# A change to a kernel

A Trainium2 kernel in raw Bass. Each change is traced through the code before it is run; then its result is given, and at the end why.

## The inputs

From the reference program:

~~~python
D_MODEL = 1024
BATCH = 1
SEQ = 512
DEPTH = 2
HEAD_DIM = 64
N_RET = 6
N_NSA = 6
N_KV = 2
HPG = N_NSA // N_KV
N_GM = 4
GM_DIM = 64
RET_W = N_RET * HEAD_DIM
NSA_W = N_NSA * HEAD_DIM
GM_W = N_GM * GM_DIM
MIX_W = RET_W + NSA_W + GM_W
RET_CHUNK = 128
CMP_LEN = 32
CMP_STRIDE = 16
SEL_BLOCK = 64
N_SEL = 16
WINDOW = 512
Q_BLOCK = 128
GM_CHUNK = 128
N_BUCKETS = 32
MAX_DISTANCE = 128
ROPE_THETA = 10000.0
D_FF = -(-8 * D_MODEL // (3 * 256)) * 256
SPLIT_SIZES = (RET_W, RET_W, RET_W, RET_W, NSA_W, 3 * 2 * N_KV * HEAD_DIM, 3 * N_NSA, 2 * GM_W)
IN_W = sum(SPLIT_SIZES)
EPS = 1e-6
BIG = 1e9
NEG = -1e30
GRID_W = 64
CTX_LEN = 256
N_MIXERS = 2
N_DN_LAYERS = (DEPTH + N_MIXERS - 1) // N_MIXERS
N_DA_LAYERS = DEPTH // N_MIXERS
DN_HEADS = 8
DN_DK = 128
DN_DV = 128
DN_CONV = 5
DN_CHUNK = 64
DA_HEADS = 8
DA_DIM = 64
DA_QBLOCK = 128
ROPE_BASE = 10000.0
FFN_HIDDEN = -(-(8 * D_MODEL) // (3 * 256)) * 256
DEEPNORM_ALPHA = (2.0 * DEPTH) ** 0.25
LN_EPS = 1e-5
def setup_inputs(seed=0):
    out = dict(first_inputs(seed))
    for name, value in second_inputs(seed + 1).items():
        if name != "x":
            out[name + "_2"] = value
    return out
def setup_inputs(seed=0):
    import zlib
    import numpy as np
    out = dict(_drawn_inputs(seed))
    spreads = {}
    factors = {'nsa_q_gain': 8.0,
     'nsa_k_gain': 8.0,
     'gm_b': 6.254,
     'ffn_norm': 2.891,
     'ada_b_2': 6.155,
     'dn_norm_g_2': 31.318,
     'da_lambda_2': 4.493,
     'da_subln_g_2': 30.404,
     'rel_bias': 2.91}
    for name, (base, spread) in spreads.items():
        noise = np.random.default_rng([zlib.crc32(name.encode()), seed]).standard_normal(out[name].shape)
        drawn = base * np.exp(spread * noise) if base else spread * noise
        out[name] = jnp.asarray(drawn.astype(out[name].dtype))
    for name, factor in factors.items():
        out[name] = (out[name] * factor).astype(out[name].dtype)
    return out
~~~

## The kernel

This version passes the check below. Parts that the changes do not touch are left out, as marked.

~~~python
import math
import numpy as np
import concourse.bass as bass
from concourse import mybir
from concourse.alu_op_type import AluOpType as ALU
F32 = mybir.dt.float32
F32R = mybir.dt.float32r
ACT = mybir.ActivationFunctionType
AX = mybir.AxisListType
P = 128
EPS = 1e-6
D = 1024
# ... lines 13 to 41 left out
                  ("w2k", 256), ("w2v", 64), ("ws", 512), ("gm_b", 4)):
    SM[_name] = (_at, _n)
    _at += _n
N_SM = _at
C1 = {}
_at = 0
for _name, _n in (("decay", 3072), ("cos", 512), ("sin", 512), ("causal", 128),
                  ("blk", 128), ("flip", 128), ("valid", 1)):
    C1[_name] = (_at, _n)
    _at += _n
N_C1 = _at
def table(*parts):
    out, at = {}, 0
    for name, n in parts:
        out[name] = (at, n)
        at += n
    return out, at
C2, N_C2 = table(("tri", 256), ("gmask", 256), ("imask", 256), ("b16", 64), ("corner16", 64), ("eye", 64), ("zero_eye", 64), ("norm_g", 128),
                  ("ln", 48))
DN, N_DN = table(("conv", 60), ("alog", 8), ("dt", 8))
N_WAB = 2 * 16
C3, N_C3 = table(("subln_column", 1))
C0 = {"ident": (0, 128), "ones": (128, 128)}
N_C0 = 256
def t5_bucket(dist):
    n = np.maximum(dist, 0)
    nf = np.maximum(n, 1).astype(np.float32)
    large = 16 + (np.log(nf / np.float32(16)) / np.float32(math.log(8)) * np.float32(16)).astype(np.int32)
    return np.where(n < 16, n, np.minimum(large, 31))
class Arena:
    def __init__(self, tensor, start, end):
        self.tensor, self.at, self.end = tensor, start, end
    def take(self, *shape):
        n = int(np.prod(shape))
        start, self.at = self.at, self.at + n
        assert self.at <= self.end, (self.at, self.end)
        v = self.tensor[:, start:start + n]
        if len(shape) == 2:
            v = v.rearrange("p (a b) -> p a b", b=shape[1])
        elif len(shape) == 3:
            v = v.rearrange("p (a b c) -> p a b c", b=shape[1], c=shape[2])
        return v
class Chained:
    def __init__(self, eng, sem):
        self.eng, self.sem, self.n = eng, sem, 0
    def link(self, instruction):
        self.n += 1
        instruction.then_inc(self.sem, 1)
        self.eng.wait_ge(self.sem, self.n)
def cols(table, tile, name, *shape):
    at, n = table[name]
    v = tile[:, at:at + n]
    if len(shape) == 2:
        v = v.rearrange("p (a b) -> p a b", b=shape[1])
    return v
class Semaphores:
    def __init__(self, nc):
        sem = nc.alloc_semaphore
        self.sv_taken = sem("sv_taken")
        self.st_ps = sem("st_ps")
        self.vstd_ready = sem("vstd_ready")
        self.ov_summed = sem("ov_summed")
        self.osq_ready = sem("osq_ready")
        self.kn_ps = sem("kn_ps")
        self.vms_ready = sem("vms_ready")
        self.values_ready = sem("values_ready")
        self.hid_ps = sem("hid_ps")
        self.sv_ps = sem("sv_ps")
        self.kcv_ps = sem("kcv_ps")
        self.kn_std = sem("kn_std")
        self.kc_sq = sem("kc_sq")
        self.pt_ready_dve = sem("pt_ready_dve")
        self.v_ready = sem("v_ready")
        self.hid_ready = sem("hid_ready")
        self.st_ready = sem("st_ready")
        self.s_ready = sem("s_ready")
        self.ov_weighted = sem("ov_weighted")
        self.heads_ps = sem("heads_ps")
        self.heads_mixed = sem("heads_mixed")
        self.kb_ready = sem("kb_ready")
        self.o_taken = sem("o_taken")
        self.vsq_ready = sem("vsq_ready")
        self.p_ready = sem("p_ready")
        self.factor_ready = sem("factor_ready")
        self.s_ps = sem("s_ps")
        self.ov_taken = sem("ov_taken")
        self.pt_ps = sem("pt_ps")
        self.o_ps = sem("o_ps")
        self.combined_pool = sem("combined_pool")
        self.heads_copied = sem("heads_copied")
        self.mods_loaded = sem("mods_loaded")
        self.ov_ps = sem("ov_ps")
        self.ab_ps = sem("ab_ps")
        self.mods_ready = sem("mods_ready")
        self.ab_done = sem("ab_done")
        self.softplus_ready = sem("softplus_ready")
        self.prefix_ready = sem("prefix_ready")
        self.prefix_turned = sem("prefix_turned")
        self.convolved = sem("convolved")
        self.decay_ps = sem("decay_ps")
        self.neg_abs_ready = sem("neg_abs_ready")
        self.exps_ready = sem("exps_ready")
        self.pt_ready = sem("pt_ready")
        self.lam_exps_ready = sem("lam_exps_ready")
        self.lam_loaded = sem("lam_loaded")
        self.log_decay_ready = sem("log_decay_ready")
        self.qkv_silu = sem("qkv_silu")
        self.lam_sums_ready = sem("lam_sums_ready")
        self.nstd_ready = sem("nstd_ready")
        self.tok_taken = sem("tok_taken")
        self.sq_ready = sem("sq_ready")
        self.stat_done = sem("stat_done")
        self.combined = sem("combined")
        self.tok_done = sem("tok_done")
        self.head_normed = sem("head_normed")
        self.swap_landed = [sem(f"swap_landed{i}") for i in range(4)]
        self.head_sq_ready = sem("head_sq_ready")
        self.head_ms_ready = sem("head_ms_ready")
        self.gate_rows_loaded = sem("gate_rows_loaded")
        self.head_sq_summed = sem("head_sq_summed")
        self.head_std_ready = sem("head_std_ready")
        self.padding_ready = sem("padding_ready")
        self.pool_events = sem("pool_events")
        self.pe_events = sem("pe_events")
        self.act_events = sem("act_events")
        self.dve_events = sem("dve_events")
        self.loaded = sem("loaded")
        self.pe_chain = sem("pe_chain")
        self.dve_chain = sem("dve_chain")
        self.pool_chain = sem("pool_chain")
        self.act_chain = sem("act_chain")
        self.arrived = sem("arrived")
        self.mm_taken = sem("mm_taken")
        self.lo_ready = sem("lo_ready")
        self.piece_used = sem("piece_used")
        self.mm_done = sem("mm_done")
        self.x_hi_ready = sem("x_hi_ready")
        self.hs_ready = sem("hs_ready")
        self.tr_done = sem("tr_done")
        self.tr_taken_act = sem("tr_taken_act")
        self.x_lo_ready = sem("x_lo_ready")
        self.x_added = sem("x_added")
        self.stats_ready = sem("stats_ready")
        self.var_ready = sem("var_ready")
        self.dev_ready = sem("dev_ready")
        self.centred = sem("centred")
        self.head_scaled = sem("head_scaled")
        self.x_normed = sem("x_normed")
        self.centred_dve = sem("centred_dve")
        self.rows_loaded = sem("rows_loaded")
        self.silu_ready = sem("silu_ready")
        self.hid_taken = sem("hid_taken")
        self.gate_ps = sem("gate_ps")
        self.hs_used = sem("hs_used")
        self.last_inverse = sem("last_inverse")
        self.last_scaled = sem("last_scaled")
        self.last_shifted = sem("last_shifted")
        self.hs_hi_ready = sem("hs_hi_ready")
        self.std_ready = sem("std_ready")
        self.cond_ready = sem("cond_ready")
        self.ostd_ready = sem("ostd_ready")
        self.meansq_ready = sem("meansq_ready")
        self.squares_ready = sem("squares_ready")
        self.cond_padded = sem("cond_padded")
        self.cond_loaded = sem("cond_loaded")
        self.ng_turned = sem("ng_turned")
# ... lines 208 to 231 left out
        self.used_in = {
# ... lines 233 to 245 left out
            "da": span(self.p_ready, self.arrived),
# ... lines 247 to 269 left out
    S = Semaphores(nc)
    k.S = S
# ... lines 272 to 287 left out
    k.psum = nc.alloc_psum_tensor("psum", [P, 8, 512], F32)
    k.ps = k.psum[:, :, :]
# ... lines 290 to 297 left out
    tiles = Arena(xt_operands, 0, 2 * KT * SEQ).take(16, SEQ)
# ... lines 299 to 329 left out
    k.both = lambda nt: (k.xTh, k.xTl) if nt > NT1 else (k.x1h, k.x1l)
# ... lines 331 to 459 left out
    for _ in range(n):
# ... lines 461 to 467 left out
    dve, S = e.eng, k.S
# ... lines 469 to 508 left out
def no_pool(k, e, _=None):
    pass
def setup_act(k, e):
    act, S, T = e.eng, k.S, k.T
# ... lines 513 to 529 left out
    dve, S = e.eng, k.S
# ... lines 531 to 541 left out
    S = k.S
# ... lines 543 to 547 left out
    S = k.S
# ... lines 549 to 552 left out
    S = k.S
# ... lines 554 to 556 left out
    S = k.S
# ... lines 558 to 564 left out
    S = k.S
# ... lines 566 to 571 left out
    for i, (at, n) in enumerate(((0, 512), (512, 384))):
        last = pe.matmul(k.ps[:, flip_bank(h) + i, 0:n], flip, k.hankel[:, h, at:at + n], start=True, stop=True)
    last.then_inc(S.flip_ps, 1)
def flips_dve(k, dve, h):
    S = k.S
# ... lines 577 to 581 left out
        at = 415 - P * i
        ins = dve.tensor_copy(k.biasc[:, h, i, 0:N_CMP], flipped[:, at:at + 16 * (N_CMP - 1) + 1:16])
    ins.then_inc(S.flip_taken, 1)
class Turn:
# ... lines 586 to 591 left out
    def each(self):
        return [(n, kt, t0, slice(t0 * P, (t0 + m) * P)) for n, (kt, t0, m) in enumerate(self.jobs)]
class TurnPe:
    def __init__(self, k, pe, src, turn, released, source=None, made=None, made_from=0):
        self.k, self.pe, self.src, self.turn, self.released, self.n = k, pe, src, turn, released, 0
# ... lines 597 to 617 left out
def turn_scaled_act(k, e, dst, turn, scale=None, before={}):
    act, S = e.eng, k.S
# ... lines 620 to 625 left out
def turn_scaled_dve(k, e, dst, turn, scale=None, halfway=None, before={}):
    dve, S = e.eng, k.S
# ... lines 628 to 639 left out
def turn_shifted_act(k, e, dst, turn, scale, shift, before={}):
    act, S = e.eng, k.S
# ... lines 642 to 647 left out
def turn_shifted_dve(k, e, dst, turn, before={}):
    dve, S = e.eng, k.S
    def rest(n):
        _, kt, t0, span = turn.each()[n]
# ... lines 652 to 665 left out
    act, S = e.eng, k.S
# ... lines 667 to 676 left out
    dve, S = e.eng, k.S
# ... lines 678 to 684 left out
    act, S = e.eng, k.S
# ... lines 686 to 691 left out
def rms_dve(k, e, name, turn, before={}):
    dve, S = e.eng, k.S
# ... lines 694 to 697 left out
def in_t_pe(k, e, slot):
    pe, S = e.eng, k.S
# ... lines 700 to 704 left out
    turn = TurnPe(k, pe, k.hn, IN_TURN, S.x_lo_ready)
    turn.upto(4)
    for g in range(13):
# ... lines 708 to 720 left out
        for kt in range(KT):
# ... lines 722 to 728 left out
            last = product3(k, pe, k.ps[:, g % 4, :], pair(w, slice(at, at + P)), pair((k.x1h, k.x1l), kt),
# ... lines 730 to 735 left out
        at = NG_AT + 2 * NG * kt
# ... lines 737 to 745 left out
        last = pe.transpose(k.ps[:, 5, 2 * NG * t:2 * NG * (t + 1)], k.tmp[0:2 * NG, t * P:(t + 1) * P],
                            k.ident[0:2 * NG, 0:2 * NG])
    last.then_inc(k.S.ng_turned, 1)
def pair(v, *index):
    return tuple(part[(slice(None),) + index] for part in v)
def in_t_act(k, e, _):
    act, S = e.eng, k.S
# ... lines 753 to 772 left out
    dve, S = e.eng, k.S
# ... lines 774 to 808 left out
def in_tok_pe(k, e, slot):
    pe, S = e.eng, k.S
# ... lines 811 to 816 left out
    for c in range(3):
        for part in range(2):
            w = take_split(k, pe, slot, 2 * c + part)
            for t in range(NT1):
# ... lines 821 to 825 left out
                for i in range(4 if n >= NT1 or part else 0):
                    last = product3(k, pe, k.ps[:, 4 + t, :], pair((k.x1h, k.x1l), 4 * part + i, slice(t * P, (t + 1) * P)),
                                    pair(w, slice(512 * i, 512 * i + 512)), part == 0 and i == 0, part == 1 and i == 3)
                if part == 1:
                    last.then_inc(S.tok_done, 1)
            if c == 0 and part == 0:
                for i in range(4):
                    quarter_ready(k, pe, i)
                    for t in range(NT1):
                        product3(k, pe, k.ps[:, 4 + t, :], pair((k.x1h, k.x1l), i, slice(t * P, (t + 1) * P)),
                                 pair(w, slice(512 * i, 512 * i + 512)), i == 0, False)
            piece_used(k, slot)
def in_tok_act(k, e, _):
    act, S = e.eng, k.S
# ... lines 840 to 847 left out
    for n in range(12):
# ... lines 849 to 857 left out
        out, ps = k.tok[:, t, c, :], k.ps[:, 4 + n % 4, :]
        if c == 0:
            act.activation(out, ps, ACT.Copy).then_inc(S.tok_taken, 1)
        elif c == 1:
# ... lines 862 to 866 left out
    dve, S = e.eng, k.S
# ... lines 868 to 890 left out
def compress_hidden_pe(k, pe, slot):
    S = k.S
    pe.wait_ge(S.kb_ready, 4)
    for j in range(2):
        w1 = take_raw(k, pe, slot).rearrange("p (l c) -> p l c", c=64)
        for l in range(32):
            a, r = divmod(l, 16)
            for g in range(2):
                rows = slice(64 * g, 64 * g + 64)
                rhs = k.kb[rows, 2 * j + a, :].rearrange("p (n r) -> p n r", r=16)[:, a:a + N_CMP, r]
                last = pe.matmul(k.ps[0:64, 6 + g, 32 * j:32 * j + N_CMP], w1[rows, l, :], rhs,
# ... lines 902 to 907 left out
    S = k.S
# ... lines 909 to 915 left out
    S = k.S
# ... lines 917 to 922 left out
        last = pe.matmul(k.ps[0:N_CMP, 7, 64 + 64 * g:128 + 64 * g], k.hidc[0:64, 2 + g, 0:N_CMP], w2v[0:64, :],
                         start=True, stop=True)
# ... lines 925 to 931 left out
    S = k.S
# ... lines 933 to 947 left out
    S = k.S
# ... lines 949 to 966 left out
    S = k.S
# ... lines 968 to 989 left out
def retention_pe(k, e, slot):
    pe, S = e.eng, k.S
    def scores(p):
        for n, (j, g) in enumerate(RET_SCORES):
            rows = slice(64 * g, 64 * g + 64)
            if p:
                pe.wait_ge(S.st_ready, 8 * (p - 1) + last_in_bank(j, g))
            if p == 1 and j == 2:
                pe.wait_ge(S.sv_taken, 2 * g + 2)
            pe.matmul(ret_scores(k, j, g), k.tt[rows, 3 + p, j * P:(j + 1) * P], k.tt[rows, p, j * P:SEQ],
                      start=True, stop=True).then_inc(S.st_ps, 1)
    def values(p):
# ... lines 1002 to 1004 left out
        elif p == 1:
# ... lines 1006 to 1014 left out
    def turned_back(p):
# ... lines 1016 to 1018 left out
        last.then_inc(S.o_ps, 1)
    scores(0)
# ... lines 1021 to 1025 left out
    scores(1)
    turned_back(0)
    values(1)
    scores(2)
# ... lines 1030 to 1034 left out
def retention_act(k, e, _):
    act, S = e.eng, k.S
    compress_act(k, act)
    act.activation(k.small[:, 254:255], k.eps, ACT.Exp)
    for p in range(RET_PAIRS):
        act.wait_ge(S.heads_ps, p + 1)
        act.activation(k.ret_turned(p), k.ps[:, ret_bank(p), :], ACT.Copy).then_inc(S.heads_copied, 1)
        act.wait_ge(S.o_ps, p + 1)
# ... lines 1043 to 1045 left out
    dve, S = e.eng, k.S
# ... lines 1047 to 1091 left out
def nsa_pe(k, e, slot, behind_scores):
    pe, S = e.eng, k.S
    def scores(s):
        hp, i, br = PAIRS[s]
        for g in range(2):
            rows = slice(64 * g, 64 * g + 64)
            if s >= 2:
                pe.wait_ge(S.s_ready, 2 * (s - 2) + g + 1)
            keys = k.kc[rows, 0:N_CMP] if br == 0 else k.tt[rows, 10 + br, 0:(i + 1) * P]
            pe.matmul(k.ps[:, 2 * (s % 2) + g, 0:pair_keys(s)], k.tt[rows, 6 + hp, i * P:(i + 1) * P], keys,
                      start=True, stop=True).then_inc(S.s_ps, 1)
    def turn(v):
        nk = pair_keys(v)
        for g in range(2):
            pe.wait_ge(S.p_ready, 2 * v + g + 1)
            if v >= 1:
                pe.wait_ge((S.pt_ready, S.pt_ready_dve)[g], v)
            for j in range(0, nk, P):
                m = min(P, nk - j)
                last = pe.transpose(k.ps[0:m, 4 + g, j:j + P], k.pexp(v, g)[:, j:j + m], k.ident)
            last.then_inc(S.pt_ps, 1)
    def weigh(v):
        hp, i, br = PAIRS[v]
        b = v // 3
        if v % 3 == 0 and b >= 2:
            pe.wait_ge(S.ov_taken, b - 1)
        for g in range(2):
            pe.wait_ge((S.pt_ready, S.pt_ready_dve)[g], v + 1)
            at = VCOLS * (3 * g + br)
            out = k.ps[:, 6 + b % 2, at:at + VCOLS]
            if br == 0:
                last = pe.matmul(out, k.ptr(v, g)[0:N_CMP, 0:P], k.vcs[0:N_CMP, g, :], start=True, stop=True)
            else:
                for j in range(i + 1):
                    last = pe.matmul(out, k.ptr(v, g)[:, j * P:(j + 1) * P], k.vs[:, j, br - 1, g, :],
                                     start=j == 0, stop=j == i)
            last.then_inc(S.ov_ps, 1)
    for j in range(N_PAIRS // 2 + 2):
        turned_too = 1 <= j <= N_PAIRS // 2
        if j < N_PAIRS // 2:
            scores(2 * j)
            scores(2 * j + 1)
# ... lines 1134 to 1137 left out
        if j >= 2:
            weigh(2 * j - 3)
# ... lines 1140 to 1144 left out
        if turned_too:
            weigh(2 * j - 2)
def nsa_act(k, e, _):
    act, S = e.eng, k.S
    for s in range(N_PAIRS + 2):
        if 1 <= s <= N_PAIRS:
            v = s - 1
            nk = pair_keys(v)
            for g in range(2):
# ... lines 1154 to 1156 left out
                act.activation(k.pexp(v, g)[:, 0:nk], k.sneg(v, g)[:, 0:nk], ACT.Exp,
                               bias=k.nmax[:, 2 * v + g:2 * v + g + 1], scale=-1.0).then_inc(S.p_ready, 1)
# ... lines 1159 to 1168 left out
def nsa_dve(k, e, behind_biased):
    dve, S = e.eng, k.S
    def biased(s, g):
        hp, i, br = PAIRS[s]
        nk, h = pair_keys(s), hp + 3 * g
        dve.wait_ge(S.s_ps, 2 * s + g + 1)
        if s >= 2:
            dve.wait_ge(S.p_ready, 2 * (s - 2) + g + 1)
# ... lines 1177 to 1213 left out
def nsa_pool(k, e, _=None):
    pool, S = e.eng, k.S
# ... lines 1216 to 1223 left out
        hp, i, _ = PAIRS[3 * b]
# ... lines 1225 to 1229 left out
def rows_pe(k, e, slot, xT, nt, chunks, turn=None):
    pe, S = e.eng, k.S
    def product(c, part, t, i, w):
        return product3(k, pe, k.ps[:, (c * nt + t) % 8, :], pair(xT, 4 * part + i, slice(t * P, (t + 1) * P)),
                        pair(w, slice(512 * i, 512 * i + 512)), part == 0 and i == 0, part == 1 and i == 3)
# ... lines 1235 to 1263 left out
    turn = TurnPe(k, e.eng, k.mix, ROWS_TURN[NT1], k.S.x_lo_ready, made=k.S.head_scaled, made_from=RET_AT // P)
# ... lines 1265 to 1269 left out
    S = k.S
# ... lines 1271 to 1282 left out
    dve, S = e.eng, k.S
# ... lines 1284 to 1289 left out
def ffn_pe(k, e, slot, xT, hs, nt, between=None, late=None, turn=None):
    pe, S = e.eng, k.S
    def down(w, c, f, t):
# ... lines 1293 to 1300 left out
        last = product3(k, pe, k.ps[:, 4 * (1 - c) + t, :], pair(hs[j % len(hs)], slice(t * P, (t + 1) * P)),
                        pair(w, slice(512 * (f % 4), 512 * (f % 4) + 512)), f == 0, f == FT - 1)
        if f == FT - 1:
            last.then_inc(S.mm_done, 1)
    for f in range(FT):
# ... lines 1306 to 1308 left out
        for half in range(2):
            for kt in range(KT):
# ... lines 1311 to 1315 left out
                last = product3(k, pe, k.ps[:, 2 * (f % 2) + half, 0:nt * P], pair(w, slice(c, c + P)), pair(xT, kt),
# ... lines 1317 to 1339 left out
    for _ in range(2):
        piece_used(k, slot)
def ffn_act(k, e, silu, hid, hs, nt, between=None, late=None):
    act, S = e.eng, k.S
# ... lines 1344 to 1366 left out
    dve, S = e.eng, k.S
# ... lines 1368 to 1414 left out
    S = k.S
    buffer = n % 2 if n < len(ADA_AT) else 0
    before = n - 2 if n < len(ADA_AT) else n - 1
# ... lines 1418 to 1423 left out
    S = k.S
# ... lines 1425 to 1438 left out
    S = k.S
    pe.wait_ge(S.ada_row0, KT * (group + 1))
    pe.wait_ge(S.ada_row1, KT * (group + 1))
    for row in range(2):
# ... lines 1443 to 1447 left out
    S = k.S
# ... lines 1449 to 1452 left out
        last = pe.transpose(k.ps[:, bank, P * blk:P * blk + P], k.ada_out[:, group, P * blk:P * blk + P], k.ident)
    last.then_inc(S.ada_tr, 1)
def ada_take_dve(k, dve, group):
    S = k.S
# ... lines 1457 to 1461 left out
    S = k.S
# ... lines 1463 to 1467 left out
    pe, S = e.eng, k.S
# ... lines 1469 to 1482 left out
    turn = TurnPe(k, pe, k.hn, FFN1_TURN, S.x_lo_ready)
# ... lines 1484 to 1488 left out
    act, S, T = e.eng, k.S, k.T
# ... lines 1490 to 1493 left out
def cond_pool(k, e, _=None):
# ... lines 1495 to 1499 left out
    act, S, T = e.eng, k.S, k.T
# ... lines 1501 to 1553 left out
def place2(k, arena, arena_end, x_mem):
# ... lines 1555 to 1563 left out
    rows = Arena(k.arena_operands, rt_at, rt_at + 1024)
    k.prefix_rows, k.pick = rows.take(512), rows.take(512)[:, 0:2 * NT2]
# ... lines 1566 to 1622 left out
    k.aq = a.take(HEADS, SEQ)
    k.ak = a.take(HEADS, NT2 * P)
# ... lines 1625 to 1645 left out
    turn = TurnPe(k, pe, k.x, FFN_TURN[nt], k.S.tr_taken_act, source)
# ... lines 1647 to 1653 left out
def modt_act(k, e, layer, which, nt, before={}):
    turn_shifted_act(k, e, k.both(nt), FFN_TURN[nt], mod_scale(k, layer, which), mod_shift(k, layer, which), before)
def modt_dve(k, e, nt, before={}):
# ... lines 1657 to 1662 left out
    S = k.S
# ... lines 1664 to 1676 left out
        row = (c // 4) * P + 32 * (c % 4) + n % 2
# ... lines 1678 to 1684 left out
    act, S, T = e.eng, k.S, k.T
# ... lines 1686 to 1693 left out
    modt_act(k, e, 0, 0, NT2, before={4: [constants]})
# ... lines 1695 to 1699 left out
SEGS = ((0, 512, 0), (512, 256, 516))
def qkv_dst(k, n):
    return (k.qT[:, n, :] if n < 4 else k.kT[:, n - 4, :]) if n < 8 else k.vT[n % 4]
def head_columns_pe(k, pe, slot, n, segs, turn=None, between=None):
    S = k.S
# ... lines 1705 to 1708 left out
    for s, (at, m, _) in enumerate(segs):
        for kt in range(KT):
# ... lines 1711 to 1715 left out
            last = product3(k, pe, k.ps[:, 2 * (n % 2) + s, 0:m], pair(k.w, slice(col, col + P)),
                            pair((k.xTh, k.xTl), kt, slice(at, at + m)), kt == 0, kt == KT - 1)
# ... lines 1718 to 1722 left out
def gate_products_pe(k, pe):
    pe.wait_ge(k.S.hs_ready, 1)
    for s, (at, m, _) in enumerate(SEGS):
# ... lines 1726 to 1733 left out
        last = pe.transpose(k.ps[:, 6, 2 * N_WAB * t:2 * N_WAB * (t + 1)], k.ab[0:2 * N_WAB, t * P:(t + 1) * P],
                            k.ident[0:2 * N_WAB, 0:2 * N_WAB])
# ... lines 1736 to 1745 left out
def head_turned_pe(k, pe, v):
    S = k.S
# ... lines 1748 to 1750 left out
    elif v == HALF:
        pe.wait_ge(S.head_ms_ready, 3)
    elif v > HALF:
        pe.wait_ge(S.tr_taken_act, first_turns(k) + v - HALF)
    for t in range(NT2):
        last = pe.transpose(k.ps[:, turn_banks(v)[t // 4], (t % 4) * P:(t % 4) * P + P], qkv_dst(k, v)[:, t * P:(t + 1) * P],
                            k.ident)
    last.then_inc(S.tr_done, 1)
def head_turned_act(k, act, v):
    S = k.S
# ... lines 1761 to 1772 left out
    S = k.S
# ... lines 1774 to 1782 left out
ROW_PARTS = (slice(0, 2 * NT2), slice(64, 64 + 2 * NT2))
# ... lines 1784 to 1800 left out
def qkv_pe(k, e, slot, _):
    pe = e.eng
    turn = modt_turn_pe(k, pe, NT2) if k.half == 0 else None
    for n in range(N_QKV + 2):
        if n == N_QKV:
            pe.wait_ge(k.S.mm_taken, N_QKV - 1)
        if n < N_QKV:
            head_columns_pe(k, pe, slot, n, SEGS, turn)
# ... lines 1809 to 1833 left out
    S = k.S
# ... lines 1835 to 1840 left out
    S = k.S
# ... lines 1842 to 1845 left out
def qkv_act(k, e, _):
    act, S = e.eng, k.S
# ... lines 1848 to 1852 left out
    for n in range(N_QKV + 2):
        if 1 <= n <= N_QKV:
            v = n - 1
            act.wait_ge(S.convolved, v + 1)
            for at, m, to in SEGS:
                last = act.activation(qkv_dst(k, v)[:, at:at + m], k.conv[v % 2][:, to:to + m], ACT.Silu)
            last.then_inc(S.qkv_silu, 1)
        if n < N_QKV:
# ... lines 1861 to 1863 left out
            for s, (at, m, to) in enumerate(SEGS):
# ... lines 1865 to 1888 left out
    S = k.S
# ... lines 1890 to 1898 left out
    S = k.S
# ... lines 1900 to 1905 left out
    S = k.S
# ... lines 1907 to 1910 left out
def norms_folded_dve(k, dve, e):
    S = k.S
# ... lines 1913 to 1916 left out
    for d in range(2):
        half = slice(4 * d, 4 * d + 4)
# ... lines 1919 to 1921 left out
    for d in range(2):
        half = slice(4 * d, 4 * d + 4)
# ... lines 1924 to 1928 left out
    dve, S = e.eng, k.S
# ... lines 1930 to 1938 left out
        for at, end in ((0, 2), (514, 518), (774, 776)):
# ... lines 1940 to 1991 left out
    at = {}
    for engine, ops in ORDERS.items():
        n = 0
        for turn in range(N_STEPS + LAST_BACK):
# ... lines 1996 to 2009 left out
    return tuple((taker, s, of) for taker, of in TAKEN_BOTH[name]) if d == BOTH else ((TAKEN[name], s, d),)
def rings():
    place, last = {}, {}
# ... lines 2013 to 2029 left out
        engine, n = AT[name, s, d]
# ... lines 2031 to 2052 left out
BLOCKS = tuple(slice(32 * n, 32 * n + 32) for n in range(4))
PAIRED = (slice(0, 64), slice(64, P))
def inner(r):
    return slice(r.start % 64, r.start % 64 + 32)
def halves(d):
    return (slice(0, 64), slice(64, P)) if d == 0 else (slice(64, P), slice(0, 64))
# ... lines 2059 to 2062 left out
def scan_pe(k, e, slot, _):
# ... lines 2064 to 2082 left out
    def blocks(out, lhs, rhs, tiles=BLOCKS):
# ... lines 2084 to 2089 left out
    def of(d, name, a=None):
# ... lines 2091 to 2103 left out
        at = 2 * CHUNKS[d][s] + d
# ... lines 2105 to 2161 left out
    def z0(s):
# ... lines 2163 to 2166 left out
        for h in range(HALF):
            for d in range(2):
                for rows, _ in quarters(d):
                    last = pe.matmul(out[rows, h, :], k.buf[d]["wy"][rows, 1, h, :], k.buf[d]["wy"][rows, 0, h, :],
                                     start=True, stop=True)
        st.done(last)
    def y1(s):
# ... lines 2174 to 2177 left out
        for h in range(HALF):
            for d in range(2):
                for rows, others in quarters(d):
                    last = pe.matmul(out[rows, h, :], k.buf[d]["low"][others, h, rows], k.buf[d]["x"][others, h, others],
                                     start=True, stop=True)
        st.done(last)
    def xx1(s):
# ... lines 2185 to 2188 left out
        for h in range(HALF):
            for rows in BLOCKS:
                last = pe.matmul(out[rows, h, :], k.both_buf["z0"][rows, h, :], k.both_buf["y1"][rows, h, :],
                                 start=True, stop=True)
        st.done(last)
    def w2y2(s):
# ... lines 2195 to 2198 left out
        for h in range(HALF):
            for d in range(2):
                rows, others = halves(d)
                x, low = k.buf[d]["x"], k.buf[d]["low"]
                pe.matmul(w[rows, h, :], x[rows, h, rows], k.ident[rows, rows], start=True, stop=True)
                last = pe.matmul(y[rows, h, :], low[others, h, rows], x[others, h, others], start=True, stop=True)
        st.done(last)
    def xx2(s):
# ... lines 2207 to 2210 left out
        for h in range(HALF):
            for rows in PAIRED:
                last = pe.matmul(out[rows, h, :], k.both_buf["w2"][rows, h, :], k.both_buf["y2"][rows, h, :],
# ... lines 2214 to 2231 left out
def scan_act(k, e, _):
# ... lines 2233 to 2267 left out
    def v1c(s, d):
        if runs("v1c", s):
            st.begin("v1c", s, d, (("xx1", BOTH),))
            for rows, others in quarters(d):
                last = act.activation(k.buf[d]["x"][rows, :, others], small(k, "xx1", s, BOTH)[rows, :, :], ACT.Copy)
# ... lines 2273 to 2289 left out
def scan_dve(k, e, _):
# ... lines 2291 to 2336 left out
    def v1c(s, d):
        if runs("v1c", s):
            st.begin("v1c", s, d, (("xx1", BOTH),))
            for rows, others in quarters(d):
                last = dve.tensor_copy(k.buf[d]["x"][rows, :, others], small(k, "xx1", s, BOTH)[rows, :, :])
# ... lines 2342 to 2346 left out
    def v2a(s, d):
        if runs("v2a", s):
            rows, others = halves(d)
            st.begin("v2a", s, d, (("xx2", BOTH),))
            st.done(dve.tensor_copy(k.buf[d]["x"][rows, :, others], middle(k, "xx2", s, BOTH)[rows, :, :]))
# ... lines 2352 to 2414 left out
    act, S = e.eng, k.S
# ... lines 2416 to 2422 left out
    dve, S = e.eng, k.S
# ... lines 2424 to 2442 left out
    act, S, T = e.eng, k.S, k.T
# ... lines 2444 to 2455 left out
    dve, S = e.eng, k.S
# ... lines 2457 to 2467 left out
    turn = TurnPe(k, e.eng, k.mixed[src], ROWS_TURN[nt], k.S.x_lo_ready, made=k.S.head_scaled if src == "a" else None)
# ... lines 2469 to 2481 left out
    before = {q: [first.quarter] for q in range(QUARTERS)}
# ... lines 2483 to 2489 left out
        before = {0: [scaled(0), scaled(1), first.quarter], 1: [scaled(2), first.quarter], 2: [scaled(3), first.quarter],
                  3: [scaled(4), scaled(5), scaled(6), scaled(7), first.quarter]}
# ... lines 2492 to 2499 left out
    dve, S = e.eng, k.S
# ... lines 2501 to 2503 left out
        row = k.gt[:, gate + t // 4, 512 * c:512 * c + 512]
# ... lines 2505 to 2524 left out
    dve, S = e.eng, k.S
# ... lines 2526 to 2532 left out
    act, S = e.eng, k.S
    act.wait_ge(S.var_ready, 1)
    act.activation(k.small[:, 120:120 + nt], k.small[:, 112:112 + nt], ACT.Sqrt).then_inc(S.dev_ready, 1)
def normed_act(k, e, index, nt, rows):
    act, S = e.eng, k.S
# ... lines 2538 to 2540 left out
    act.dma_start(rows, k.T["ln"][index:index + 1].broadcast_to([P, 2, D])).then_inc(S.rows_loaded, 16)
def normed_dve(k, e, nt):
    dve, S = e.eng, k.S
# ... lines 2544 to 2546 left out
def rows_pool(k, e, rows, nt):
    pool, S = e.eng, k.S
    pool.wait_ge(S.rows_loaded, 16)
    for t in range(nt):
        e.link(pool.tensor_tensor(k.x[:, t, :], k.x[:, t, :], rows[:, 0, :], ALU.mult))
        pool.tensor_tensor(k.x[:, t, :], k.x[:, t, :], rows[:, 1, :], ALU.add).then_inc(S.x_normed, 1)
def row_dve(k, dve, rows, t, beta):
    S, x = k.S, k.x[:, t, :]
    if beta:
        dve.wait_ge(S.x_normed, t + 1)
        dve.tensor_tensor(x, x, rows[:, 1, :], ALU.add).then_inc(S.combined, 1)
    else:
        dve.wait_ge(S.rows_loaded, 16)
        dve.tensor_tensor(x, x, rows[:, 0, :], ALU.mult).then_inc(S.x_normed, 1)
def last_act(k, e):
    act, S = e.eng, k.S
# ... lines 2563 to 2576 left out
    pool, S = e.eng, k.S
# ... lines 2578 to 2582 left out
def last_dve(k, e, n):
    dve, S = e.eng, k.S
    c, t = divmod(n, NT1)
    half = slice(512 * c, 512 * c + 512)
# ... lines 2587 to 2610 left out
    ffn_pe(k, e, slot, k.both(NT1), k.hs_ring, NT1, turn=normed_turn_pe(k, e.eng, NT1))
# ... lines 2612 to 2637 left out
def ffn_all_pe(k, e, slot, _):
    pe, S = e.eng, k.S
    xT = k.both(NT2)
    spin_pe(k, pe, k.c2[:, 0:512], 3, 2)
    turn = normed_turn_pe(k, pe, NT2)
    for f in range(FT):
# ... lines 2644 to 2646 left out
        for half in range(2):
            for s, (at, m) in enumerate(ALL_SEGS):
                for kt in range(KT):
# ... lines 2650 to 2654 left out
                    last = product3(k, pe, k.ps[:, 4 * (f % 2) + 2 * half + s, 0:m], pair(w, slice(c, c + P)),
                                    pair(xT, kt, slice(at, at + m)), kt == 0, kt == KT - 1)
        piece_used(k, slot)
        last.then_inc(S.gate_ps, 1)
    def down(w, c, part, i, t):
        f = 4 * part + i
        j = FT * c + f
        n, bank = down_job(c, t)
# ... lines 2663 to 2667 left out
        last = product3(k, pe, k.ps[:, bank, :],
                        pair(hs_whole(k, j), slice(t * P, (t + 1) * P)),
                        pair(w, slice(512 * i, 512 * i + 512)), f == 0, f == FT - 1)
# ... lines 2671 to 2690 left out
    act, S = e.eng, k.S
# ... lines 2692 to 2711 left out
    dve, S = e.eng, k.S
# ... lines 2713 to 2745 left out
def dap_pe(k, e, slot, _):
    pe, S = e.eng, k.S
    spin_pe(k, pe, k.c2[:, 0:512], 3, 2)
    turn = normed_turn_pe(k, pe, NT2)
    for n in range(16):
        head_columns_pe(k, pe, slot, n, SEGS if n >= 8 else SEGS[:1], turn)
# ... lines 2752 to 2755 left out
    for c in range(2):
        for part in range(2):
            w = take_split(k, pe, slot, 8 + 2 * c + part)
            for t in range(NT2):
# ... lines 2760 to 2764 left out
                for i in range(4):
                    last = product3(k, pe, v_bank(k, n),
                                    pair((k.xTh, k.xTl), 4 * part + i, slice(t * P, (t + 1) * P)),
                                    pair(w, slice(512 * i, 512 * i + 512)), part == 0 and i == 0, part == 1 and i == 3)
                if part == 1:
                    last.then_inc(S.tok_done, 1)
            piece_used(k, slot)
    pe.wait_ge(S.tok_taken, 8)
    spin_pe(k, pe, k.c2[:, 0:512], 0, 3)
def da_dst(k, n):
    return k.aq[:, n, :] if n < 8 else k.ak[:, n - 8, :]
def da_swapped(k, n):
    return k.av[:, 4 + n % 4 // 2, 512 * (n % 2):512 * (n % 2) + 512]
def every_other(v, h):
    return v[h:P:2, :]
def dap_act(k, e, _):
    act, S, T = e.eng, k.S, k.T
    normed_act(k, e, 1, NT2, k.lnrow_at[1])
    act.dma_start(k.c3, T["c3"]).then_inc(S.loaded, 16)
    modt_act(k, e, 1, 0, NT2)
    act.dma_start(k.rotary, T["rotary"]).then_inc(S.loaded, 16)
    act.dma_start(k.lamt[:, 0:128].rearrange("p (a b) -> p a b", b=64), T["lam"][0:1].broadcast_to([P, 2, 64])).then_inc(S.lam_loaded, 16)
    act.dma_start(k.rb.rearrange("p (a b) -> p a b", b=64)[:, 0:2, :], T["lam"][1:2].broadcast_to([P, 2, 64])).then_inc(S.lam_loaded, 16)
    for n in range(16):
        if n == 8:
            gate_rows_act(k, e, 1)
        act.wait_ge(S.mm_done, n + 1)
        ins = act.activation(da_dst(k, n)[:, 0:512], k.ps[:, 2 * (n % 2), :], ACT.Copy,
                             scale=-HD ** -0.5 if n < 8 else 1.0)
        if n >= 8:
            ins = act.activation(da_dst(k, n)[:, 512:768], k.ps[:, 2 * (n % 2) + 1, 0:256], ACT.Copy)
        ins.then_inc(S.mm_taken, 1)
        if n >= 4:
            act.wait_ge(S.stat_done, n - 3)
        act.wait_ge(S.mm_taken, n + 1)
        for h in range(2):
            act.dma_start(every_other(da_swapped(k, n), h), every_other(da_dst(k, n)[:, 0:512], 1 - h)).then_inc(S.swap_landed[n % 4], 16)
    act.wait_ge(S.combined, NT1)
    for n in range(2 * NT2):
        c, t = divmod(n, NT2)
        act.wait_ge(S.tok_done, n + 1)
        if n == 4:
            act.wait_ge(S.stat_done, 16)
        act.activation(k.av[:, t, 512 * c:512 * c + 512], v_bank(k, n), ACT.Copy).then_inc(S.tok_taken, 1)
    act.wait_ge(S.lam_sums_ready, 1)
    act.activation(k.lamt[:, 130:132], k.lamt[:, 128:130], ACT.Exp).then_inc(S.lam_exps_ready, 1)
    act.wait_ge(S.gate_rows_loaded, 64)
def dap_dve(k, e, _):
    dve, S = e.eng, k.S
    normed_dve(k, e, NT2)
    first = FirstPiece(k, e)
    modt_dve(k, e, NT2, {**{2 * q: [first.quarter] for q in range(QUARTERS)}, KT + 1: [lambda: split_dve(k, e, 1)]})
    split_dve(k, e, 2)
    dve.wait_ge(S.loaded, 32)
    dve.wait_ge(S.lam_loaded, 32)
    lam = k.lamt[:, 0:128].rearrange("p (a b) -> p a b", b=64)
    e.link(dve.tensor_tensor(lam, lam, k.rb.rearrange("p (a b) -> p a b", b=64)[:, 0:2, :], ALU.mult))
    dve.tensor_reduce(k.lamt[:, 128:130], lam, AX.X, ALU.add).then_inc(S.lam_sums_ready, 1)
    for n in range(16):
        if n % 2 == 0 and n >= 4:
            split_dve(k, e, n // 2 + 1)
        if n >= 8:
            row_dve(k, dve, k.lnrow_at[1], *divmod(n - 8, 2))
        x = da_dst(k, n)[:, 0:512]
        dve.wait_ge(S.swap_landed[n % 4], 32 * (n // 4 + 1))
        if n:
            dve.wait_ge(S.stat_done, n)
        e.link(dve.tensor_tensor(k.ra, x, k.rotary[:, 0, :], ALU.mult))
        e.link(dve.tensor_tensor(da_swapped(k, n), da_swapped(k, n), k.rotary[:, 1, :], ALU.mult))
        dve.tensor_tensor(x, k.ra, da_swapped(k, n), ALU.add).then_inc(S.stat_done, 1)
    for n in range(9, 12):
        split_dve(k, e, n)
    dve.wait_ge(S.lam_exps_ready, 1)
    e.link(dve.tensor_tensor(k.lamt[:, 132:133], k.lamt[:, 131:132], k.lamt[:, 130:131], ALU.subtract))
    e.link(dve.tensor_scalar(k.lamt[:, 133:134], k.lamt[:, 132:133], -LAMBDA_INIT, None, ALU.add))
AUNITS = [(h, i) for h in range(HEADS) for i in range(NT1)]
KEYS = NT2 * P
HALF_KEYS = 384
def da_pe(k, e, slot, _):
    pe, S = e.eng, k.S
    n = len(AUNITS)
# ... lines 2846 to 2861 stand in the diff
            pe.wait_ge(S.combined_pool, v + 1)
        if v or part:
            pe.wait_ge(S.pt_ready, 2 * v + part)
        for j in range(3):
            at = HALF_KEYS * part + j * P
            last = pe.transpose(k.ps[:, 6, j * P:(j + 1) * P], k.ap[v % 3][:, 0, at:at + P], k.ident)
        last.then_inc(S.pt_ps, 1)
    def weigh(v):
        h, i = AUNITS[v]
        pe.wait_ge(S.pt_ready, 2 * v + 2)
        if v:
            pe.wait_ge(S.ov_taken, v)
        for j in range(NT2):
            last = pe.matmul(k.ps[:, 7, 0:P], k.apt[v % 2][:, j * P:(j + 1) * P], k.av[:, j, h * P:(h + 1) * P],
# ... lines 2876 to 2894 stand in the diff
    def turned_half(v, part):
        act.wait_ge(S.pt_ps, 2 * v + part + 1)
        if v >= 2 and part == 0:
            act.wait_ge(S.ov_ps, v - 1)
        at = HALF_KEYS * part
        act.activation(k.apt[v % 2][:, at:at + HALF_KEYS], k.ps[:, 6, 0:HALF_KEYS], ACT.Copy).then_inc(S.pt_ready, 1)
    for u in range(n + 2):
        for c in range(2):
# ... lines 2903 to 2909 stand in the diff
                               scale=-1.0, accum_out=k.asum[:, 2 * u + c:2 * u + c + 1]).then_inc(S.p_ready, 1)
            if u >= 2 and c == 1:
                turned_half(u - 2, 1)
    act.activation(k.small[:, 254:255], k.eps, ACT.Sqrt)
    act.wait_ge(S.head_ms_ready, 1)
    act.activation(k.small[:, 64:64 + 8 * NT1], k.small[:, 64:64 + 8 * NT1], ACT.Sqrt).then_inc(S.head_std_ready, 1)
def da_dve(k, e, _):
    dve, S = e.eng, k.S
# ... lines 2918 to 2924 stand in the diff
            v = u - 4
            h, i = AUNITS[v]
            dve.wait_ge(S.ov_ps, v + 1)
            dve.tensor_scalar(k.amix[:, i, h * P:(h + 1) * P], k.ps[:, 7, 0:P], k.arec[:, 2 * v:2 * v + 1],
# ... lines 2929 to 2934 stand in the diff
            dve.tensor_tensor_reduce(out=k.asq, in0=unit, in1=unit, scale=1.0, scalar=0.0, op0=ALU.mult, op1=ALU.add,
                                     accum_out=k.small[:, 8 * i + h:8 * i + h + 1]).then_inc(S.head_sq_summed, 1)
        if 1 <= u <= n:
            v = u - 1
            rec, fac = k.arec[:, 2 * v:2 * v + 2], k.afac[:, v:v + 1]
            dve.wait_ge(S.p_ready, 2 * v + 2)
# ... lines 2941 to 2948 stand in the diff
            dve.scalar_tensor_tensor(p[:, 0, :], p[:, 1, :], fac, p[:, 0, :], ALU.mult, ALU.add).then_inc(S.combined, 1)
    part = 1.0 - LAMBDA_INIT
    dve.wait_ge(S.head_sq_summed, n)
    dve.tensor_scalar(k.small[:, 64:64 + 8 * NT1], k.small[:, 0:8 * NT1], 1.0 / (P * part ** 2), EPS / part ** 2, ALU.mult,
                      ALU.add).then_inc(S.head_ms_ready, 1)
    dve.wait_ge(S.head_std_ready, 1)
    dve.reciprocal(k.small[:, 0:8 * NT1], k.small[:, 64:64 + 8 * NT1])
def da_pool(k, e, _):
    pool, S = e.eng, k.S
    for u in range(len(AUNITS)):
        pool.wait_ge(S.factor_ready, u + 1)
        p = k.ap[u % 3][:, :, HALF_KEYS:KEYS]
        e.link(pool.tensor_tensor(p[:, 1, :], p[:, 1, :], k.afac[:, u:u + 1].broadcast_to([P, HALF_KEYS]), ALU.mult))
        pool.tensor_tensor(p[:, 0, :], p[:, 0, :], p[:, 1, :], ALU.add).then_inc(S.combined_pool, 1)
PER_HALF = [(qkv_pe, qkv_act, qkv_dve, no_pool, None), (scan_pe, scan_act, scan_dve, scan_pool, None)]
AFTER = [(z_pe, z_act, z_dve, no_pool, None), (proj_pe, proj_act, proj_dve, no_pool, ("o", NT2)),
         (ffn_all_pe, ffn_all_act, ffn_all_dve, ffn_all_pool, None), (dap_pe, dap_act, dap_dve, no_pool, None),
         (da_pe, da_act, da_dve, da_pool, None),
         (proj_pe, proj_act, proj_dve, no_pool, ("a", NT1)), (ffn3_pe, ffn3_act, ffn3_dve, ffn3_pool, None)]
def second_pe(k, e, slot):
    for k.half in range(2):
        for f, _, _, _, arg in PER_HALF:
            f(k, e, slot, arg)
            stage_end(k, e, "pe")
    for f, _, _, _, arg in AFTER:
        f(k, e, slot, arg)
        stage_end(k, e, "pe")
def second_act(k, e):
    for k.half in range(2):
        for _, f, _, _, arg in PER_HALF:
            f(k, e, arg)
            stage_end(k, e, "act")
    for _, f, _, _, arg in AFTER:
        f(k, e, arg)
        stage_end(k, e, "act")
    e.eng.wait_ge(k.S.stored, 16 * NT1)
def second_dve(k, e):
    for k.half in range(2):
        for _, _, f, _, arg in PER_HALF:
            f(k, e, arg)
            stage_end(k, e, "dve")
    for _, _, f, _, arg in AFTER:
        f(k, e, arg)
        stage_end(k, e, "dve")
def second_pool(k, e):
    for half in range(2):
        for (_, _, _, f, arg), stage in zip(PER_HALF, (f"qkv{half}", "scan")):
            f(k, e, arg)
            stage_end_pool(k, e, stage)
    for (_, _, _, f, arg), stage in zip(AFTER, ("z", "projo", "ffn_all", "dap", "da", "proja", "ffn3")):
        f(k, e, arg)
        stage_end_pool(k, e, stage)
def k_tiles(w):
    return w.reshape(-1, P, w.shape[1]).transpose(1, 0, 2)
def chunk_slabs(w):
    return [k_tiles(w[:, c:c + 512]).reshape(P, SLAB) for c in range(0, w.shape[1], 512)]
def ffn_slabs(gate, up, down):
    out = []
    for f in range(0, FT, 2):
        out.append(np.concatenate([k_tiles(m[:, (f + i) * P:(f + i + 1) * P]).reshape(P, KT * P)
                                   for i in range(2) for m in (gate, up)], axis=1))
    for c in range(2):
        for f0, nf in ((0, 8), (8, 8), (16, 6)):
            part = k_tiles(down[f0 * P:(f0 + nf) * P, 512 * c:512 * c + 512]).reshape(P, nf * 512)
            out.append(np.concatenate([part, np.zeros((P, SLAB - nf * 512), np.float32)], axis=1))
    return out
def head_slabs(w):
    return [k_tiles(w[:, c:c + 512]).reshape(P, KT, 2, 256).transpose(0, 2, 1, 3).reshape(P, SLAB)
            for c in range(0, w.shape[1], 512)]
def ada_pieces(w):
    return list(w.reshape(KT, P, 3, PIECE).transpose(2, 0, 1, 3).reshape(ADA_PIECES, P, PIECE))
def layer_slabs(w_in, w_out, gate_up, w_down, w1):
    nq = [w_in[:, 1536 + 64 * h:1600 + 64 * h] for h in range(N_NSA)]
    kv = [w_in[:, 1920 + P * i:1920 + P * (i + 1)] for i in range(6)]
    groups = [w_in[:, P * i:P * (i + 1)] for i in range(6)]
    groups += [np.concatenate([nq[i], nq[i + 3]], axis=1) for i in range(3)]
    groups += [kv[0], kv[1], kv[2], kv[4]]
    tiles = [k_tiles(g).reshape(P, 1024) for g in groups]
    ng = k_tiles(w_in[:, 2688:2706])
    ng = np.concatenate([ng, np.zeros_like(ng)], axis=2).reshape(P, KT * 2 * NG)
# ... lines 3029 to 3063 left out
def small_params(v):
    out = np.zeros((DEPTH, P, N_SM), np.float32)
    for l in range(DEPTH):
        def put(name, a, rows=P):
            at, n = SM[name]
            out[l, :rows, at:at + n] = a
# ... lines 3070 to 3174 left out
~~~

## The check

Each version is built for the chip and then run in the instruction-level simulator with its race detector on. The run must end, and the outputs must be finite and agree with the reference within bounds. A version can fail by a data race, a semaphore race, a deadlock, NaN or inf, wrong values, a read of memory that it has not written, or a refusal by the build. The simulator fills memory that was never written with NaN and refuses most reads of bytes that still belong to an earlier tile.

## Change 1, to the kernel above

~~~diff
--- before.py
+++ after.py
@@ -2846,16 +2846,13 @@
     def scores(u):
         h, i = AUNITS[u]
         if u >= 2:
-            pe.wait_ge(S.p_ready, 2 * u - 1)
-        elif u == 1:
-            pe.wait_ge(S.p_ready, 1)
-        for at, m, _ in SEGS:
-            for c in range(2):
-                rows = slice(64 * c, 64 * c + 64)
-                last = pe.matmul(da_scores(k, u, c)[:, at:at + m], k.aq[rows, h, i * P:(i + 1) * P],
-                                 k.ak[rows, h, at:at + m], start=True, stop=True)
-                if at:
-                    last.then_inc(S.s_ps, 1)
+            pe.wait_ge(S.p_ready, 2 * u - 2)
+        for c, at, m in ((0, 0, 512), (1, 0, 256), (1, 256, 512), (0, 512, 256)):
+            rows = slice(64 * c, 64 * c + 64)
+            last = pe.matmul(da_scores(k, u, c)[:, at:at + m], k.aq[rows, h, i * P:(i + 1) * P],
+                             k.ak[rows, h, at:at + m], start=True, stop=True)
+            if at:
+                last.then_inc(S.s_ps, 1)
     def turn(v, part):
         if part == 0:
             pe.wait_ge(S.combined, v + 1)
@@ -2876,19 +2873,21 @@
                              start=j == 0, stop=j == NT2 - 1)
         last.then_inc(S.ov_ps, 1)
     spin_pe(k, pe, k.c2[:, 0:512], 7, 1)
-    for u in range(n + 3):
-        if u < n:
-            scores(u)
-        if 2 <= u < n + 2:
-            turn(u - 2, 0)
-        if u >= 3:
-            weigh(u - 3)
-        if 2 <= u < n + 2:
-            turn(u - 2, 1)
+    for pair in range(0, n + 2, 2):
+        if pair < n:
+            scores(pair)
+            scores(pair + 1)
+        for v in (pair - 2, pair - 1):
+            if v >= 0:
+                turn(v, 0)
+                if v >= 1:
+                    weigh(v - 1)
+                turn(v, 1)
+    weigh(n - 1)
     spin_pe(k, pe, k.c2[:, 0:512], 0, 3)
 def da_scores(k, u, c):
-    b = 2 * ((2 * u + c) % 3)
-    return k.ps[:, b:b + 2, :].rearrange("p a b -> p (a b)")[:, 0:KEYS]
+    b = 3 * (u % 2)
+    return k.ps[:, b:b + 3, :].rearrange("p a b -> p (a b)")[:, KEYS * c:KEYS * c + KEYS]
 def da_act(k, e, _):
     act, S = e.eng, k.S
     n = len(AUNITS)
@@ -2903,7 +2902,7 @@
             if u >= 2 and c == 0:
                 turned_half(u - 2, 0)
             if u < n:
-                act.wait_ge(S.o_ps, 2 * u + c + 1)
+                act.wait_ge(S.o_ps, 2 * u + 2)
                 if u >= 3 and c == 0:
                     act.wait_ge(S.pt_ps, 2 * (u - 2))
                 act.activation(k.ap[u % 3][:, c, :], da_scores(k, u, c), ACT.Exp, bias=k.amin[:, 2 * u + c:2 * u + c + 1],
@@ -2918,7 +2917,7 @@
     n = len(AUNITS)
     def lowest(u, c):
         at = 2 * u + c
-        dve.wait_ge(S.s_ps, at + 1)
+        dve.wait_ge(S.s_ps, 2 * u + 2)
         dve.tensor_reduce(k.amin[:, at:at + 1], da_scores(k, u, c), AX.X, ALU.min).then_inc(S.o_ps, 1)
     for u in range(n + 4):
         if u >= 4:
@@ -2929,6 +2928,7 @@
                               None, ALU.mult).then_inc(S.ov_taken, 1)
         if u < n:
             lowest(u, 0)
+            lowest(u, 1)
         if u >= 4:
             unit = k.amix[:, i, h * P:(h + 1) * P]
             dve.wait_ge(S.ov_taken, v + 1)
@@ -2941,8 +2941,6 @@
             e.link(dve.reciprocal(rec, k.asum[:, 2 * v:2 * v + 2]))
             dve.scalar_tensor_tensor(fac, rec[:, 1:2], k.asum[:, 2 * v:2 * v + 1], k.lamt[:, 133:134],
                                      ALU.mult, ALU.mult).then_inc(S.factor_ready, 1)
-        if u < n:
-            lowest(u, 1)
         if 1 <= u <= n:
             p = k.ap[v % 3][:, :, 0:HALF_KEYS]
             dve.wait_ge(S.factor_ready, v + 1)
~~~

### Trace

1. The diff, hunk by hunk.
- `scores(u)`: the wait becomes `S.p_ready, 2 * u - 2` for u >= 2, and the u == 1 wait is removed. Four matmuls in the order (c, at, m) = (0,0,512), (1,0,256), (1,256,512), (0,512,256), with `s_ps` incremented where `at` is nonzero.
- The PE loop now goes by pairs, and a local is named `pair`. `weigh(n - 1)` follows the loop.
- `da_scores`: three PSUM banks per unit, base `3 * (u % 2)`, columns `KEYS * c` onward.
- ACT: the exp waits `o_ps` 2u+2 for either c.
- DVE: `lowest` waits `s_ps` 2u+2, and `lowest(u, 1)` moves up to stand directly behind `lowest(u, 0)`.

2. Shapes. NT2 is 6, so KEYS = 768, and two halves are 1536 = 3 × 512 columns, exactly three banks. For u = 0, c = 0 takes columns 0–767 (bank 0 and the first half of bank 1); c = 1 takes 768–1535 (the second half of bank 1 and bank 2). For odd u the banks are 3–5. Banks 6 (`turn`) and 7 (`weigh`) stay outside.

3. Does any matmul cross a bank? (0,0,512) writes 0–511, bank 0. (1,0,256) writes 768–1023, bank 1 second half. (1,256,512) writes 1024–1535, bank 2. (0,512,256) writes 512–767, bank 1 first half. Each output stays in one bank, and the key slices cover 0–767 for both c.

4. Two groups share bank 1, both with `start=True`. The Trainium skill's page on PSUM says that the first-matmul flag clears written bits over the bank and leaves the data. Each group here is one matmul with `stop=True`, so no later matmul needs the cleared bits. The values of the second half survive the fourth matmul.

5. The same page warns that different row tiles must not write one bank at once. Matmul 2 uses rows 64–127 and matmul 4 uses rows 0–63, both in bank 1 and on all 128 output partitions. Can they overlap? Between them stands matmul 3, on rows 64–127 like matmul 2 and in bank 2. The TensorE page of the Trainium skill says that matmuls start and end in program order; matmul 3 needs the row groups that matmul 2 streams through, and matmul 4 starts no earlier than matmul 3. Matmul 4 also shares rows 0–63 with matmul 1, which streams 512 columns against matmul 2's 256. The neighbours that can run together are 1 with 2 (banks 0, 1) and 3 with 4 (banks 2, 1). Matmul 4 of u and matmul 1 of u+1 share rows and differ in bank. The order chosen separates the two writers of bank 1 by a same-row matmul. No semaphore stands between them, so some doubt about the detector's rule remains.

6. Do the semaphores cover matmuls without an increment? Increments come from matmuls 3 and 4, two per unit, so 2u+2 is reached at the completion of matmul 4. Matmuls 1 and 2 complete earlier by in-order completion. `dve.wait_ge(S.s_ps, 2 * u + 2)` therefore holds both reductions behind all four writes, which bank 1 needs.

7. ACT against DVE in a shared bank. `lowest(u, 1)` reads banks 1 and 2, while exp(u, 0) reads 0 and 1. Could these collide? ACT waits `o_ps` 2u+2; DVE alone adds one per `lowest`, so both reductions are complete before either exp starts. `nmin` values arrive in `k.amin` by the same increments.

A correction to the name: the buffer is `k.amin`, columns 2u and 2u+1.

8. PE rewriting banks. scores(2) writes banks 0–2 after `p_ready` 2, both exps of u = 0. Scores(3) writes 3–5 after `p_ready` 4, u = 1. Scores(31) waits 60, unit 29. Since exps follow both reductions, DVE reads are ordered as well.

9. Units 0 and 1 have no wait. Unit 1 now writes banks 3–5 without the old `p_ready` 1. Earlier readers are the ACT copies from `v_bank` in `dap_act`; `dap_pe` itself waits only for `tok_taken` 8 of 12. Those banks and `stage_end` are left out. Unit 0 previously wrote banks 0–3 with no wait inside this stage, and the opening `spin_pe` sits ahead of any wait too. The semaphores of a stage are also listed for reuse in `used_in`, and PE, ACT and DVE each call `stage_end`, Pool `stage_end_pool`. The printed lines do not settle it; they show no reader left over.

10. Deadlock, first trips (n = 32). PE: scores 0 and 1. DVE u = 0 gives `o_ps` 2; ACT exps give `p_ready` 2. DVE u = 1 reduces unit 1 and gives `factor_ready` 1 and `combined` 1. ACT u = 1 gives `p_ready` 4. PE pair 2: scores(2) needs 2 and scores(3) needs 4, both reached before ACT blocks at u = 2 on `pt_ps` 1. Then turn(0,0) needs `combined` 1 and `combined_pool` 1. ACT copies half 0, does the exps for u = 2 (`o_ps` 6, from `s_ps` 6, already issued), and waits for turn(0,1), which needs `pt_ready` 1. All are met. turn(1,0) needs `combined` 2 from DVE u = 2, whose `p_ready` 4 is there.

11. A middle trip, pair 6. scores(7) waits `p_ready` 12, the exps of u = 5. ACT u = 5 needs `pt_ps` 7 (turn(3,0) in pair 4), `ov_ps` 2 (weigh(1) in pair 4), and `o_ps` 12 from DVE u = 5, whose lead is `ov_ps` 2. All precede pair 6. turn(5,0) wants `combined` 6 from DVE u = 6, which first needs `ov_ps` 3 (weigh(2), pair 4) and `s_ps` 14 (scores(6)). weigh(4) wants `ov_taken` 4, DVE u = 7, with `ov_ps` 4 from weigh(3) earlier in pair 6. No cycle.

12. The last trip. range(0, 34, 2) ends at 32: no scores, turns 30 and 31, weigh 29 and 30, then weigh(31). It waits `pt_ready` 64 and `ov_taken` 31; DVE u = 34 supplies the latter after `ov_ps` 31. Every turn and weigh runs once, in the old relative order, so the waits on `k.apt`, bank 6 and bank 7 keep their counts.

13. Buffers `k.ap[u % 3]`: exp(u) waits `pt_ps` 2(u-2), that is both turns of u-3. The DVE and Pool combines of u-3 precede those turns. Nothing is lost by pairing.

14. The name `pair` becomes local in `da_pe`. The nested `scores`, `turn` and `weigh` index `k.aq`, `k.ak`, `k.ap` and `k.av` directly and never call the function `pair`; helpers use the global one.

15. DVE neighbours: between the moved `lowest(u, 1)` and the reciprocal the wait on `p_ready` 2v+2 remains, and `scalar_tensor_tensor` into p waits `factor_ready`. `o_ps`, `s_ps` and `p_ready` each show one incrementing engine in these lines.

16. Weighing. No fault was found. The riskiest access is the pair of different-row-tile writes into bank 1 (or 4), closed by matmul 3 `(1, 256, 512)` standing between them; next is unit 1's unguarded first write, resting on the unseen stage end. The forecast is a pass, with a PSUM conflict as the leading alternative.

Verdict before the run: it passes the check (chance of passing: 83 in 100).

### Result

The version failed with a data race.

~~~text
PsumBankConflict: PSUM bank conflict (core 0): PE WRITE(psum) and the earlier PE WRITE(psum) both use PSUM bank 1, partitions 0-31, and nothing orders them: the earlier instruction is PE instruction #16589 and engine PE is only synchronized with PE instructions through #16586. PSUM collision: two Tensor Engine matmuls from different row tiles (stationary operands at SBUF partitions 64 and 0, tiling mode 64x128) write the same PSUM bank quadrant (partitions 0-127 and 0-127) without ordering. The PE array runs different row tiles of one tiling mode concurrently; on trn2 this is NRT error 1004 (PSUM_COLLISION) at 4 or more fp32 columns per matmul and silently wrong sums at 1-2 columns.
Prior Instruction I-19185 :  PE Matmult out=[dt.float32@psum_set+768:[[4096, 128], [1, 256]]] in=[dt.float32@arena_set+1572864:[[24512, 64], [1, 256]], dt.float32@arena_set+1568768:[[24512, 64], [1, 128]]] start_tensor_calc=True stop_tensor_calc=True tile_size=(64, 128) tile_position=(64, 0) 
Current Instruction I-19187 :  PE Matmult out=[dt.float32@psum_set+512:[[4096, 128], [1, 256]]] in=[dt.float32@arena_set+4608:[[24512, 64], [1, 256]], dt.float32@arena_set:[[24512, 64], [1, 128]]] start_tensor_calc=True stop_tensor_calc=True tile_size=(64, 128) tile_position=(0, 0)  update:S[s_ps]++1
~~~

## Trying a fix

Step 5 named this pair but judged it separated. The earlier write, PE #16589 (I-19185), fills `psum_set+768` from tile position (64, 0): `(1, 0, 256)` of unit 0. The current I-19187 fills `psum_set+512` from position (0, 0): `(0, 512, 256)`. Both lie in bank 1, columns 512 to 1023. PE is synchronized only through #16586, so issuing `(1, 256, 512)` between them orders nothing. The packed `da_scores` sets this off: both c now share a middle bank, bank 4 for odd u. A repair can make PE wait for the first writer. `(1, 256, 512)` already raises `s_ps` to 2u+1 and completes behind it, so a wait on that count before the fourth matmul serves every unit and keeps three banks per unit.

~~~diff
--- before.py
+++ after.py
@@ -2849,4 +2849,6 @@
             pe.wait_ge(S.p_ready, 2 * u - 2)
         for c, at, m in ((0, 0, 512), (1, 0, 256), (1, 256, 512), (0, 512, 256)):
+            if (c, at) == (0, 512):
+                pe.wait_ge(S.s_ps, 2 * u + 1)
             rows = slice(64 * c, 64 * c + 64)
             last = pe.matmul(da_scores(k, u, c)[:, at:at + m], k.aq[rows, h, i * P:(i + 1) * P],
~~~

Earlier units give 2u increments and the third matmul one more, so the wait is met without another engine and cannot deadlock. The fourth matmul's increment follows the wait, and the reductions still wait for 2u+2. The kernel already relied on an increment covering earlier matmuls. The remaining risk is unit 1 writing banks 4 and 5 without `p_ready` 1, where a reader from `dap_act` could show; the unseen stage end likely covers it. A pass is expected. Chance of passing: 82 in 100.

The patched version passed the check.

The run confirms that a wait on matmul 3's `s_ps` count orders the two row tiles' writes; the patched version was not run on a chip. The patch cures the fault. It gives up the overlap of matmuls 3 and 4; an increment of a separate semaphore on matmul 2, waited for before matmul 4, would order the same pair without waiting for matmul 3. That the stage end covers unit 1's first write stays a guess about left-out lines.

## Why change 1 failed

The rule is in the message and on the Trainium skill's PSUM page: different row tiles may not write one bank at once, and software must synchronize them. Before the change no bank was shared within a unit: `2 * ((2 * u + c) % 3)` gave the two `c` of a unit different pairs of banks, and a pair was reused by a later unit only behind the wait on `p_ready`.

The message gives error 1004 on trn2 at four or more fp32 columns per matmul, and here there are 256. Whether these two writes, with matmul 3 between them, would overlap on a chip is not run.

The trace in hindsight. Step 5 went wrong. It found the exact pair and the exact rule, then closed with "The order chosen separates the two writers of bank 1 by a same-row matmul." It assumed that matmul 3 delays matmul 4 until matmul 2 is done. Program order of starts and ends lets neighbours overlap. The printed code has no wait between the matmuls, and that alone showed the pair unordered. Step 16 repeated the false closing and ranked a pass first.

Step 6 holds for DVE, which waits for the later increment. Between different row tiles of one tiling mode, in-order completion alone does not keep PE's own writes to one bank quadrant apart; in the patched version PE itself waits for such an increment. Within one row tile queue order is enough.

Step 7's correction of "the name" addresses a slip in its own wording, not in the code. The unguarded first write of unit 1, noted in step 9, is unchanged in the patched version, which met no complaint.

To carry over. When a change packs matmul outputs of two row tiles of one tiling mode into the same 32-partition quadrant of one PSUM bank, look for a semaphore wait or an explicit drain that covers the first write's completion before the second; a matmul issued between them counts as neither.
